# A change to a kernel

A Trainium2 kernel in raw Bass. Each change is traced through the code before it is run; then its result is given, and at the end why.

## The inputs

From the reference program:

~~~python
D_MODEL = 1024
BATCH = 1
SEQ = 1024
DEPTH = 1
N_META = 16
ATTN_WIDTH = D_MODEL // 2
SSM_WIDTH = D_MODEL - ATTN_WIDTH
N_ATTN_HEADS = 4
QK_DIM = ATTN_WIDTH // N_ATTN_HEADS // 2
V_DIM = 2 * QK_DIM
ROT_DIM = QK_DIM // 4
ROPE_THETA = 500000.0
SSM_GROUP = 16
N_SSM_GROUPS = SSM_WIDTH // SSM_GROUP
SSM_STATE = 64
D_FF = -(-8 * D_MODEL // (3 * 256)) * 256
Q_BLOCK = 128
EPS = 1e-6
QK_COLS = N_ATTN_HEADS * QK_DIM
V_COLS = N_ATTN_HEADS * V_DIM
IN_COLS = 4 * QK_COLS + V_COLS + SSM_WIDTH
_first_inputs = first_inputs
_narrow_inputs = first_inputs
D_PLE = 256
RET_HEAD_DIM = 128
RET_WIDTH = D_MODEL // 2
RET_HEADS = RET_WIDTH // RET_HEAD_DIM
RET_CHUNK = 128
RWKV_HEAD_DIM = 64
RWKV_WIDTH = D_MODEL - RET_WIDTH
RWKV_HEADS = RWKV_WIDTH // RWKV_HEAD_DIM
DECAY_LORA = 64
AAA_LORA = 64
GATE_LORA = 128
D_FF_2 = ((8 * D_MODEL + 3 * 256 - 1) // (3 * 256)) * 256
RET_COLS = 4 * RET_WIDTH
RWKV_COLS = 3 * RWKV_WIDTH + DECAY_LORA + AAA_LORA + GATE_LORA
def setup_inputs(seed=0):
    out = dict(first_inputs(seed))
    for name, value in second_inputs(seed + 1).items():
        if name != "x":
            out[name + "_2"] = value
    return out
def setup_inputs(seed=0):
    import zlib
    import numpy as np
    out = dict(_drawn_inputs(seed))
    spreads = {}
    factors = {}
    for name, (base, spread) in spreads.items():
        noise = np.random.default_rng([zlib.crc32(name.encode()), seed]).standard_normal(out[name].shape)
        drawn = base * np.exp(spread * noise) if base else spread * noise
        out[name] = __import__('jax').numpy.asarray(drawn.astype(out[name].dtype))
    for name, factor in factors.items():
        out[name] = (out[name] * factor).astype(out[name].dtype)
    return out
~~~

## The kernel

This version passes the check below. Parts that the changes do not touch are left out, as marked.

~~~python
import math
from contextlib import ExitStack
import numpy as np
import concourse.bass as bass
from concourse import mybir
F32, F32R, BF16 = mybir.dt.float32, mybir.dt.float32r, mybir.dt.bfloat16
ACT = mybir.ActivationFunctionType
ALU = mybir.AluOpType
X_AXIS = mybir.AxisListType.X
MUL, ADD, SUB = ALU.mult, ALU.add, ALU.subtract
P = 128
D = 1024
T = 1024
META = 16
L = META + T
KT = D // P
NT = T // P
BANK = 512
FF = 2816
FT = FF // P
EPS = 1e-6
HEADS, QK, VD = 4, 64, 128
ROT, THETA = QK // 4, 500000.0
LAM_INIT = 0.8 - 0.6 * math.exp(-0.3 * 0)
GROUPS, SG, SN = 32, 16, 64
OCT = 8
NOCT = L // OCT
BLOCKS, RUN = 10, NOCT // 10
PAIRS = GROUPS // 2
GB = 8
LAGS = OCT + 1
RH, RD = 4, 128
WH, WN = 8, 64
CH = 64
RW_TILES = 14
RW_ORDER = (12, 13) + tuple(range(12))
SLOTS = 6
U_SSM, U_V, U_QK, U_GLU, U_OUT = 0, 4, 8, 16, 18
# ... lines 39 to 48 left out
AT_W = AT_ACT + 2 * KT * L * 4
AT_CONST = AT_W + 2 * SLOTS * 4096
ARENA = AT_CONST + 7168
# ... lines 52 to 54 left out
    def post(self, ins, sem):
        ins.then_inc(sem, 1)
        self.given[sem.name] = self.given.get(sem.name, 0) + 1
        return self.given[sem.name]
    def give(self, ins, sem):
        self.eng.wait_ge(sem, self.post(ins, sem))
# ... lines 61 to 63 left out
def build(nc, t):
    place = lambda name, shape, dt, at: nc.alloc_sbuf_tensor_at(name, shape, dt, offset=at)
# ... lines 66 to 73 left out
    ones = place("ones", [P, P], F32, AT_CONST + 512)
# ... lines 75 to 79 left out
    eps_col = small[:, 255:256]
    ps = nc.alloc_psum_tensor("ps", [P, 8, BANK], F32)
# ... lines 82 to 86 left out
    AT_MIX = AT_KEEP + 4352
    AT_HEADS = ARENA + 33408
    AT_PROJ = AT_HEADS + 39168
    AT_OUT = AT_PROJ + 10496
    NEAR = META + BANK
# ... lines 92 to 100 left out
    w_hi_made, w_ready, unit_done = sem("w_hi_made"), sem("w_ready"), sem("unit_done")
    act_step, dve_step = sem("act_step"), sem("dve_step")
# ... lines 103 to 113 left out
    acts, ws = (act_hi, act_lo), (w_hi, w_lo)
# ... lines 115 to 123 left out
    FAR = [("u", m, s) for m in range(4) for s in (0, 2)] + [("u", m, 1) for m in range(4)] + [("v", i, 1) for i in range(HALF, NT)] + [("qk", m, 1) for m in range(8)]
    FAR_U = 12
    FAR_PIECES = sum(1 if s == 2 else 4 for _, _, s in FAR) + 1
# ... lines 127 to 136 left out
    def far_done(n):
        kind, m, _ = FAR[n]
# ... lines 139 to 143 left out
    TB, TG, TQ = 8, 4, 2
    u_in = place("u_in", [P, GROUPS, NOCT], F32, ARENA)
    xs = place("xs", [P, 2, PAIRS, NOCT + 1], F32, ARENA + 16640)
    tables_at = {}
    at = AT_HEADS
    for name, shape in (("ssm_vec", [P, 3, PAIRS]), ("wv", [P, 24, PAIRS]), ("b_t", [P, 2, PAIRS, SG]), ("c_t", [P, 2, PAIRS, SG]), ("c_n", [P, 2, PAIRS, SG]),
                        ("bb", [P, 2, PAIRS, SG]), ("pw", [P, 2, PAIRS, LAGS]), ("d_t", [P, PAIRS, SG]), ("ca", [P, 2, 2, TQ, LAGS, SG]),
                        ("cab", [P, 2, TQ * LAGS * SG]), ("g_t", [P, 2, 2, TQ, OCT, SG]), ("g_tmp", [P, 2, TQ * OCT * SG]), ("gt_out", [P, 2, TQ, 2, P]),
                        ("kd", [SG, TG, 2 * P])):
        tables_at[name] = place(f"{name}_s", shape, F32, at)
# ... lines 154 to 166 stand in the diff
    m_t = place("m_t", [P, TG, P], F32, AT_OUT + 4384)
    factors_ready = sem("factors_ready")
    ssm_landed = sem("ssm_landed")
    ca_ready, tables_stored, g_ready, g_turned, gt_ready = sem("ca_ready"), sem("tables_stored"), sem("g_ready"), sem("g_turned"), sem("gt_ready")
    kd_psum, kd_ready, ssm_s, ssm_x, ssm_scanned = (
        sem("kd_psum"), sem("kd_ready"), sem("ssm_s"), sem("ssm_x"), sem("ssm_scanned"))
    tab_landed = sem("tab_landed")
    y_psum, y_kept, y_landed = sem("y_psum"), sem("y_kept"), sem("y_landed")
    def attention_tiles(h, at):
        pairs, keys, tiles = 2 - h, META + BANK * (h + 1), HALF * (h + 1) + 1
        tiles_at = {}
        for name, shape, dt in (("q_pair", [P, pairs, 2, BANK], F32), ("k_pair", [P, pairs, 2, keys], F32), ("v_pair", [P, pairs, tiles, 2 * VD], F32),
                                ("e_br", [P, 2, 2, keys], F32), ("a_t", [P, tiles, P], F32), ("o_n", [P, 2, VD], F32), ("o_sq", [P, VD], BF16)):
# ... lines 180 to 187 left out
    o_normed, o_turned, o_hi, o_lo = sem("o_normed"), sem("o_turned"), sem("o_hi"), sem("o_lo")
    qk_landed, v_landed = sem("qk_landed"), sem("v_landed")
    HEAD_UNITS = HEADS * HALF
    ATT_STEPS = 1 + 4 * (HEAD_UNITS + 1)
# ... lines 192 to 201 left out
    def score_rows(h, u, br):
        n = (unit_of(h, u)[1] + 1) * P + META
# ... lines 204 to 215 stand in the diff
        sem("y_hi"), sem("y_lo"), sem("glu_psum"), sem("glu_sig"), sem("glu_sq"), sem("glu_sum"), sem("glu_root"),
        sem("glu_prod"), sem("glu_hi"), sem("glu_lo"))
# ... lines 218 to 333 left out
        sem(f"rw_{name}") for name in ("mm", "dve", "act", "pool", "norm", "turn", "rooted")]
# ... lines 335 to 369 left out
                [ff_unit(f, kind, m)] if part == 0 else [] for kind, m, part in FF_CHUNKS]
# ... lines 371 to 378 stand in the diff
                    + token_starts(range(U_PLE, U_PLE + 10)) + [[]] * NORM_STEPS)
    def spread(total, n):
        return [total * (k + 1) // n - total * k // n for k in range(n)]
    def fills(norm, proj, rest):
# ... lines 383 to 411 stand in the diff
                EVENTS[phase].append(("dense", len(ORDER)))
            done += n
        assert done == len(dense) and len(mix) == len(FILLS[phase])
    ORDER += [(1, u) for chunk in dense_starts for u in chunk]
    AT = {key: pos for pos, key in enumerate(ORDER)}
# ... lines 417 to 419 left out
    def _(sp):
        for pos, (_, u) in enumerate(ORDER):
            if pos >= SLOTS:
                sp.wait_ge(unit_done, pos - SLOTS + 1)
            sp.dma_start(w_raw[:, pos % SLOTS], t["weights"][u]).then_inc(w_landed[pos % SLOTS], 16)
    @block.gpsimd
    def _(pool):
        made = [0]
        def split_to(n):
            for pos in range(made[0], min(n, len(ORDER))):
                s = pos % SLOTS
                raw = w_raw[:, s]
                pool.wait_ge(w_landed[s], 16 * (pos // SLOTS + 1))
                pool.tensor_tensor(w_hi[:, s], raw, ones[:, 0:1].to_broadcast([P, 1024]), MUL).then_inc(w_hi_made, 1)
                pool.wait_ge(w_hi_made, pos + 1)
                pool.tensor_tensor(w_lo[:, s], raw, w_hi[:, s].bitcast(F32), SUB).then_inc(w_ready, 1)
                made[0] = pos + 1
        pool_given = {}
        def give(ins, sem, value=None):
            ins.then_inc(sem, 1)
            pool_given[sem.name] = pool_given.get(sem.name, 0) + 1
            assert value in (None, pool_given[sem.name])
            pool.wait_ge(sem, pool_given[sem.name])
        def mul(out, a, b, sem=pool_step, value=None, op=MUL):
            give(pool.tensor_tensor(out, a, b, op), sem, value)
# ... lines 445 to 489 left out
        def input_factors(b):
# ... lines 491 to 497 left out
            mul(second, back(1), inp(1))
            mul(g_t[:, b % 2, 0], first, second, op=SUB)
# ... lines 500 to 511 stand in the diff
            for side, started in EVENTS[phase]:
                split_to(started + 4)
# ... lines 514 to 517 left out
    def _(act):
        tally = Tally(act)
        give, post, take = tally.give, tally.post, tally.take
        loads = [0, 0, 0]
        stores = [0, 0, 0]
        def fn(out, in_, func, **kw):
            return act.activation(out, in_, func, **kw)
# ... lines 525 to 528 left out
        def load_row(c, n, into=row):
            g, rows, r0, _ = tiles_of(c)[n]
# ... lines 531 to 540 left out
        def spills_landed(*slots):
            for r in slots:
                act.wait_ge(spilled[r], 16 * spills[r])
# ... lines 544 to 601 left out
        def project_far():
            act.wait_ge(rope_done, ROPES)
            act.dma_start(rope[:, :, 0:BANK], t["rope"][:, :, NEAR:L]).then_inc(const_landed, 16)
            for n, (kind, m, s) in enumerate(FAR):
                if kind == "qk" and m >= 2:
                    store_far(m - 2)
                if s != 2:
# ... lines 609 to 614 stand in the diff
                    c0, c1 = SPANS[s]
                    o0, o1 = {0: (META // OCT, NEAR // OCT), 1: (0, BANK // OCT), 2: (0, META // OCT)}[s]
                    src = ps[:, n % 2, 0:c1 - c0].rearrange("p (c s) -> p c s", s=OCT)
                    give(fn(u_t[:, m % 2, :, o0:o1].rearrange("p s c -> p c s"), src, ACT.Copy), proj_kept)
                    if s:
                        first, last = (0, NEAR // OCT) if s == 2 else (NEAR // OCT, NOCT)
                        spill(t["u_scratch"][m][:, :, first:last], u_t[:, m % 2, :, 0:last - first], m % 2)
                elif kind == "v":
                    spills_landed(0)
                    act.wait_ge(*far_done(n))
# ... lines 625 to 634 stand in the diff
                    give(fn(qk_raw[:, m % 2, 0:BANK], ps[:, 0, :], ACT.Copy, scale=QK ** -0.5 if m < 4 else 1.0), proj_kept)
# ... lines 636 to 642 left out
        def load_ssm():
            for dst, name in ((ssm_vec[:, :, :], "ssm_vec"), (b_t[:, :, :, :], "ssm_b"), (c_t[:, :, :, :], "ssm_c"),
                              (glu_vec, "glu_vec")):
# ... lines 646 to 651 stand in the diff
            act.dma_start(ca2[:, :, :, :, :], t["ca_scratch"][b]).then_inc(tab_landed, 16)
            for s in range(OCT):
                act.dma_start(m_t[SG * s:SG * s + SG], t["kd_scratch"][:, TG * b:TG * b + TG, SG * (OCT - s):SG * (OCT - s) + P]).then_inc(tab_landed, 16)
        def ssm():
# ... lines 656 to 659 left out
            for b in range(TB):
# ... lines 661 to 671 left out
                act.dma_start(t["gt_scratch"][b], gt_out[:, b % 2]).then_inc(tables_stored, 16)
# ... lines 673 to 678 stand in the diff
                take(ssm_s)
                for ri in range(2):
                    give(fn(xs[:, ri, q, 1:NOCT + 1], ps[:, 2 + ri, 0:TQ * NOCT].rearrange("p (q c) -> p q c", q=TQ), ACT.Copy), ssm_x if ri else act_step)
# ... lines 682 to 688 stand in the diff
                spills_landed(1)
# ... lines 690 to 707 left out
        def exponent(h, u, br):
# ... lines 709 to 714 left out
            give(fn(attn[h]["e_br"][:, v % 2, br, 0:n], score_rows(h, u, br), ACT.Exp,
                    bias=small[:, col:col + 1], accum_out=small[:, col + 2:col + 3]), s_exp)
        def attention(h):
            if h == 0:
# ... lines 719 to 721 left out
                act.wait_ge(tables_stored, 16 * 3 * TB)
# ... lines 723 to 733 left out
            for u in range(HEAD_UNITS + 1):
                v, more = HEAD_UNITS * h + u, u < HEAD_UNITS
                for step in range(4):
# ... lines 737 to 754 left out
                    if h and u == 2 * HALF and step == 2:
# ... lines 756 to 761 stand in the diff
            c0 = (META + BANK * h) // OCT
            for m in range(4):
                for j in range(8):
                    act.dma_start(y_raw[SG * j:SG * j + SG, m], y_view[:, :, 8 * m + j, c0:c0 + BANK // OCT]).then_inc(y_landed, 16)
            yield
            act.wait_ge(y_landed, 16 * 32 * (h + 1))
            whole = lambda a, m: a[:, m].rearrange("p t c -> p (t c)")
            for m in range(4):
                give(fn(whole(y_raw, m), whole(y_raw, m), ACT.Gelu), act_step)
            for m in range(4):
                give(fn(yh[:, m], whole(y_raw, m), ACT.Copy), y_hi)
            yield
            for m in range(4):
                if m % 2:
# ... lines 776 to 786 stand in the diff
                act.wait_ge(glu_prod, 4 * (2 * h + 1) + m + 1)
                give(fn(act_hi[:, 4 + m, cols].rearrange("p (c t) -> p t c", t=OCT), y_raw[:, m], ACT.Copy), glu_hi)
            yield
        def mix_product(h):
            total = (acc_dense, acc_mix)[h]
            for j in range(2):
                for uu in range(4):
                    for k in range(HALF):
# ... lines 795 to 801 left out
                        if uu == 3:
                            if k < HALF - 1:
                                act.wait_ge(mix_psum, (HALF - 1) * (2 * h + j) + k + 1)
                            else:
                                act.wait_ge(unit_done, AT[h, U_OUT + 4 * j + 3] + 1)
# ... lines 807 to 1161 left out
        def last_product(h):
# ... lines 1163 to 1167 left out
            for j in range(2):
                for uu in range(5):
                    for k in range(HALF):
                        if uu == 3:
                            if k < HALF - 1:
                                act.wait_ge(gate_psum, (HALF - 1) * (2 * h + j) + k + 1)
                            else:
                                act.wait_ge(unit_done, AT[h, U_PLE + 5 * j + 3] + 1)
# ... lines 1176 to 1179 left out
        def dense_half(h):
            yield from out_product(h)
            yield from dense_norm(3, h)
            yield from feed_forward(1, h)
            yield from dense_norm(4, h)
# ... lines 1185 to 1191 stand in the diff
            yield from mix_product(h)
            yield from mix_norm(h)
# ... lines 1194 to 1197 left out
        act.wait_ge(ssm_landed, 16 * 6)
# ... lines 1199 to 1201 left out
        projection, states = project(), ssm()
        for side in PROJ_EVENTS:
# ... lines 1204 to 1214 stand in the diff
                next(mix if side == "mix" else dense)
            for gen in (mix, dense):
                for _ in gen:
                    pass
        for _ in dense_half(1):
# ... lines 1220 to 1223 left out
    def _(pe):
        tally = Tally(pe)
        post, take = tally.post, tally.take
# ... lines 1227 to 1254 left out
        def project_far():
            pe.wait_ge(proj_kept, len(PROJ))
            pe.wait_ge(rope_done, ROPES)
            for n, (kind, m, s) in enumerate(FAR):
                free = len(PROJ) + n - (kind != "qk")
                if n:
                    pe.wait_ge(proj_kept, free)
                for part in range(1 if s == 2 else 4):
                    if kind == "u":
                        far_inputs(n, m, s, part)
                    elif kind == "v":
                        far_values(n, m, part)
                    else:
                        dense_products(AT[1, U_QK + m], ps[:, 0, :], part, half_cols(1), 3)
                        if m and part == 1:
                            rotate_far(m - 1)
                    yield
            rotate_far(7)
            yield
# ... lines 1274 to 1308 left out
        def value_product(n, i):
            if i == 0:
                pe.wait_ge(w_ready, AT[0, U_V + 3] + 1)
            rows, c0 = (META, 0) if i == NT else (P, META + P * i)
            for k in range(KT):
# ... lines 1314 to 1317 left out
                if i == NT and k % 2:
                    mm.then_inc(unit_done, 1)
# ... lines 1320 to 1327 left out
        def ssm():
            yield
            for b in range(TB):
# ... lines 1331 to 1345 left out
                for n in range(TQ):
                    for ri in range(2):
                        mm = pe.transpose(ps[:, 6 + b % 2, P * (2 * n + ri):P * (2 * n + ri) + P], g_t[:, b % 2, ri, n].rearrange("p s h -> p (s h)"), ident[:, :])
# ... lines 1349 to 1356 stand in the diff
                for ri in range(2):
                    for n in range(TQ):
# ... lines 1359 to 1362 left out
                yield
# ... lines 1364 to 1370 stand in the diff
                    pe.wait_ge(y_kept, 2 * b)
# ... lines 1372 to 1395 left out
        def turn_weights(h, u, b):
# ... lines 1397 to 1405 left out
            else:
                if v:
                    pe.wait_ge(o_lo, v)
# ... lines 1409 to 1420 left out
        def attention(h):
            yield
            if h == 0:
                pe.wait_ge(kd_ready, TB)
                pe.wait_ge(gt_ready, TB)
            pe.wait_ge(qk_landed, 16 * 4 * (2 if h == 0 else 3))
            for u in range(HEAD_UNITS + 1):
                v, more = HEAD_UNITS * h + u, u < HEAD_UNITS
                for step in range(4):
                    if more and not late(h, u) and step < 2 - narrow(h, u):
                        scores(h, u, step)
                        if narrow(h, u):
                            scores(h, u, 1)
                    if u and step == 0:
                        turn_weights(h, u - 1, 0)
                    if u and step == 1:
                        for b in range(1, len(key_batches(unit_of(h, u - 1)[1])) + 1):
                            turn_weights(h, u - 1, b)
                    if u and step == 2:
                        if u == 1:
                            pe.wait_ge(v_landed, 16 * 2 * (2 if h == 0 else 3))
                        if h and u == 2 * HALF + 1:
                            pe.wait_ge(v_landed, 16 * 2 * 4)
                        weigh_values(h, u - 1)
                    if u and step == 3:
                        pe.wait_ge(o_normed, v)
                        post(pe.transpose(ps[:, 7, VD:2 * VD], attn[h]["o_n"][:, (v - 1) % 2], ident[:, :]), o_turned)
                    if late(h, u) and step >= 2:
                        if h and u == 2 * HALF and step == 2:
                            pe.wait_ge(qk_landed, 16 * 4 * 4)
                        if step == 2:
                            pe.wait_ge(at_ready, TURNS[v])
# ... lines 1453 to 1474 stand in the diff
        def mix_product(h):
            if h:
                pe.wait_ge(down_added, 2 * HALF * (FT // 2))
            else:
                pe.wait_ge(y_kept, 2 * TB)
                pe.wait_ge(proj_kept, len(PROJ) + len(FAR))
                pe.wait_ge(rope_done, ROPES + 8)
            for j in range(2):
                for uu in range(4):
                    if j == 0:
                        pe.wait_ge(*((o_lo, HEAD_UNITS * (h + 1)) if uu < 2 else (glu_lo, 4 * (h + 1))))
                    for k in range(HALF):
                        if j and uu == 0:
                            pe.wait_ge(mix_kept, 2 * HALF * h + k + 1)
                        token_product(AT[h, U_OUT + 4 * j + uu], k, uu, acts, tok_cols(HALF * h + k), (0, 3, 0), mix_psum)
                        yield
        def mix_norm(h):
            pe.wait_ge(mix_kept, 2 * HALF * (h + 1))
            yield from turn_rows(1, h)
        def turn_rows(c, h):
            gx, gt_ = rows_before(c, h), turns_before(c, h)
            for step in range(NORM_STEPS):
# ... lines 1497 to 1503 left out
                    post(mm, dense_turned)
# ... lines 1505 to 1511 stand in the diff
            yield from mix_product(h)
            yield from mix_norm(h)
            yield from feed_forward(0, h)
        def dense_products(pos, out, part, x, last):
            s = pos % SLOTS
            if part == 0:
                pe.wait_ge(w_ready, pos + 1)
# ... lines 1519 to 1521 left out
            if part == last:
                mm.then_inc(unit_done, 1)
# ... lines 1524 to 1535 left out
        def down(f, h, q, n):
            e = 2 * f + h
            k, j, done = n // 2, n % 2, 2 * HALF * (FT // 2 * e + q) + n
            if n == 0:
                pe.wait_ge(w_ready, AT[h, ff_unit(f, "down", 2 * q + 1)] + 1)
                pe.wait_ge(ff_lo, FT * e + 2 * q + 2)
            if done >= 2:
                pe.wait_ge(down_added, done - 1)
# ... lines 1544 to 1896 left out
        projection, states = project(), ssm()
        for side in PROJ_EVENTS:
# ... lines 1899 to 1909 stand in the diff
                next(mix if side == "mix" else dense)
# ... lines 1911 to 1913 left out
        for _ in dense_half(1):
            pass
    @block.vector
    def _(dve):
        tally = Tally(dve)
        give, post, take = tally.give, tally.post, tally.take
        def tt(out, a, b, op, signal=dve_step):
            give(dve.tensor_tensor(out, a, b, op), signal)
        def ts(out, a, s0, op0, s1=None, op1=None, signal=dve_step):
            give(dve.tensor_scalar(out, a, s0, s1, op0) if op1 is None else dve.tensor_scalar(out, a, s0, s1, op0, op1), signal)
        def stt(out, a, s, b, op0, op1, signal=dve_step):
            give(dve.scalar_tensor_tensor(out=out, in0=a, scalar=s, in1=b, op0=op0, op1=op1), signal)
        def inverse(out, a, signal=dve_step):
            give(dve.reciprocal(out, a), signal)
        def first_norm():
            tiles = tiles_of(0)
            dve.wait_ge(gain_landed, 16)
            for step in range(len(tiles) + 2):
                if 1 <= step <= len(tiles):
                    g, rows, _, _ = tiles[step - 1]
# ... lines 1934 to 1966 left out
        def project_far():
            for kind, m, s in FAR:
                if s != 2:
                    yield
                    yield
                if kind == "qk" and m:
                    rope_far(m - 1)
                if s != 2:
                    yield
                yield
            rope_far(7)
            yield
# ... lines 1979 to 2021 left out
        def attention(h):
            yield
            for u in range(HEAD_UNITS + 1):
                v, more = HEAD_UNITS * h + u, u < HEAD_UNITS
                for step in range(4):
                    if step == 0 and u and late(h, u - 1):
                        difference(h, u - 1)
                    if more and not late(h, u) and step < 2 - narrow(h, u):
                        row_maximum(h, u, step)
                        if narrow(h, u):
                            row_maximum(h, u, 1)
                    if step == 0 and u >= 2:
                        output_low(h, u - 2)
                    if u and step == 0:
                        keep_turned(h, u - 1, 0)
                    if u and step == 1:
                        for b in range(1, len(key_batches(unit_of(h, u - 1)[1])) + 1):
                            keep_turned(h, u - 1, b)
                    if more and step == 2 and not late(h, u):
                        difference(h, u)
                    if u and step == 3:
                        take(o_root)
                        r = small[:, 160 + (v - 1) % 2:161 + (v - 1) % 2]
                        stt(attn[h]["o_n"][:, (v - 1) % 2], ps[:, 7, 0:VD], r, sub_gain[:, :], MUL, MUL, o_normed)
                    if late(h, u) and step >= 2:
                        row_maximum(h, u, step - 2)
                    if u == HEAD_UNITS and step == 3:
                        output_low(h, u - 1)
                    yield
# ... lines 2051 to 2064 left out
        def discretise():
# ... lines 2066 to 2108 left out
            for n in (1, 2, 4):
                tmp = cab[:, :, 0:PAIRS * n].rearrange("p a (q h) -> p a q h", h=n)
# ... lines 2111 to 2116 left out
        def both_ways(table, power, signal):
            for ri in range(2):
                give(dve.tensor_copy(table[:, 0, ri], power[:, 0]), dve_step)
            ts(table[:, 1, 0], power[:, 1], -1.0, MUL)
            give(dve.tensor_copy(table[:, 1, 1], power[:, 1]), signal)
        def build_factors(b):
# ... lines 2123 to 2128 left out
            one, two = [cab[:, n].rearrange("p (q l h) -> p q l h", q=TQ, l=LAGS) for n in range(2)]
# ... lines 2130 to 2134 left out
            tt(ca[:, b % 2, 1], one, two, ADD, ca_ready)
        def run_powers():
# ... lines 2137 to 2178 stand in the diff
            build_factors(1)
            yield
# ... lines 2181 to 2184 left out
            for b in range(TB):
                yield
# ... lines 2187 to 2205 stand in the diff
                take(y_hi)
                tt(yl[:, m], whole(y_raw, m), yh[:, m].bitcast(F32), SUB, y_lo)
            yield
            for m in range(4):
# ... lines 2210 to 2215 stand in the diff
            for m in range(4):
                y = whole(y_raw, m)
                stt(y, y, glu_vec[:, 4 + m:5 + m], rinv[:, :], MUL, MUL, glu_prod)
            cols = slice(META + BANK * h, META + BANK * h + BANK)
            for m in range(4):
                take(glu_hi)
                turned = lambda a: a[:, 4 + m, cols].rearrange("p (c t) -> p t c", t=OCT)
                tt(turned(act_lo), y_raw[:, m], turned(act_hi).bitcast(F32), SUB, glu_lo)
            yield
# ... lines 2225 to 2244 left out
        def low_dense(h, k):
            take(dense_hi)
            for b in range(2):
                where = (slice(None), slice(4 * b, 4 * b + 4), tok_cols(HALF * h + k))
# ... lines 2249 to 2255 stand in the diff
            for n in range(8 * HALF):
                yield
            yield from mix_norm(h)
            yield from feed_forward(0, h)
        def residual_half(h):
# ... lines 2261 to 2263 left out
            for step in range(NORM_STEPS):
# ... lines 2265 to 2275 left out
                if step >= 2:
                    g, _, _, c0 = tiles[step - 2]
# ... lines 2278 to 2582 left out
        def last_product(h):
            take(p_hi_made)
            tt(p_parts[1][:, :, :], p_raw[:, :, :], p_parts[0][:, :, :].bitcast(F32), SUB, p_ready)
            for j in range(2):
                for uu in range(5):
                    for k in range(HALF):
                        if uu == 4:
# ... lines 2590 to 2592 left out
                            else:
                                dve.wait_ge(unit_done, AT[h, U_PLE + 5 * j + 4] + 1)
# ... lines 2595 to 2609 left out
        projection, states = project(), ssm()
        for side in PROJ_EVENTS:
# ... lines 2612 to 2622 stand in the diff
                next(mix if side == "mix" else dense)
# ... lines 2624 to 2626 left out
        for _ in dense_half(1):
            pass
    ctx.close()
def declare(nc, arrays):
    t = {k: nc.dram_tensor(k, a.shape, mybir.dt.from_np(a.dtype), kind="ExternalInput").ap() for k, a in arrays.items()}
    scratch = {"res": (T, D), "u_scratch": (4, P, OCT, NOCT), "qk_scratch": (8, P, L), "v_scratch": (NT + 1, P, HEADS * VD), "ca_scratch": (8, P, 2, 2, LAGS, SG), "gt_scratch": (8, P, 2, 2, P), "kd_scratch": (SG, GROUPS, 2 * P), "y_scratch": (P, GROUPS, NOCT),
               "rw": (24, P, T), "g_scratch": (NT, P, RH * RD)}
    for k, shape in scratch.items():
# ... lines 2635 to 2665 left out
    pos = np.arange(T, dtype=f)
# ... lines 2667 to 2763 left out
~~~

## The check

Each version is built for the chip and then run in the instruction-level simulator with its race detector on. The run must end, and the outputs must be finite and agree with the reference within bounds. A version can fail by a data race, a semaphore race, a deadlock, NaN or inf, wrong values, a read of memory that it has not written, or a refusal by the build. The simulator fills memory that was never written with NaN and refuses most reads of bytes that still belong to an earlier tile.

## Change 1, to the kernel above

~~~diff
--- before.py
+++ after.py
@@ -154,13 +154,12 @@
         at += 4 * math.prod(shape[1:])
     assert at <= AT_PROJ
     ssm_vec, wv, b_t, c_t, c_n, bb, pw, d_t, ca, cab, g_t, g_tmp, gt_out, kd = tables_at.values()
-    wx = place("wx", [P, 4, PAIRS], F32, AT_CONST + 6400)
     a_step = place("a_step", [P, 2, 2, PAIRS], F32, AT_CONST + 6144)
-    SCAN_PARTS = 11
+    SCAN_PARTS = 13
+    VECTOR_PAIRS = 10
     a_run = place("a_run", [P, 2, 2, PAIRS], F32, AT_OUT)
     px = place("px", [P, 2, PAIRS, RUN], F32, AT_OUT + 256)
-    local = place("local", [P, 2, 2, PAIRS, BLOCKS], F32, AT_OUT + 1920)
-    spread_tmp = place("spread_tmp", [P, 2, 4, BLOCKS - 1, RUN - 1], F32, AT_OUT + 1920)
+    scan_tmp = [place("scan_tmp_vector", [P, 2, 324], F32, AT_OUT + 1920), place("scan_tmp_pool", [P, 2, 216], F32, AT_OUT + 4512)]
     gt = place("gt", [P, 2, TQ, 2, P], F32, AT_OUT)
     yb = place("yb", [P, TG, NOCT], F32, AT_OUT)
     ca2 = place("ca2", [P, 2, TQ, LAGS, SG], F32, AT_OUT + 2080)
@@ -204,12 +203,15 @@
         first = 4 + br if narrow(h, u) else 4
         banks = (n + BANK - 1) // BANK
         return ps[:, first:first + banks, :].rearrange("p b n -> p (b n)")[:, 0:n]
-    y_raw = place("y_raw", [P, 4, OCT, BANK // OCT], F32, AT_MIX)
-    yh = place("yh", [P, 4, BANK], F32R, AT_MIX + 8192)
-    yl = place("yl", [P, 4, BANK], F32R, AT_MIX + 16384)
-    ysq = place("ysq", [P, 4, BANK], F32, AT_MIX + 24576)
-    sig = place("sig", [P, 4, BANK], F32, AT_MIX + 32768)
-    rinv = place("rinv", [P, BANK], F32, AT_MIX + 40960)
+    def glu_tiles(h):
+        at = (ARENA, AT_MIX)[h]
+        tiles_at = [place(f"y_raw_{h}", [P, 4, OCT, BANK // OCT], F32, at)]
+        for n, (name, dt) in enumerate((("yh", F32R), ("yl", F32R), ("ysq", F32), ("sig", F32))):
+            tiles_at.append(place(f"{name}_{h}", [P, 4, BANK], dt, at + 8192 * (n + 1 if h or n < 2 else 2 * n - 3)))
+        tiles_at.append(place(f"rinv_{h}", [P, BANK], F32, at + (40960 if h else 16384)))
+        return tiles_at
+    glu_at = [glu_tiles(0), glu_tiles(1)]
+    glu_bank = lambda h, m: 4 + m if h else 2 + m % 2
     glu_vec = small[:, 192:200]
     GLU_STEPS = 4
     y_hi, y_lo, glu_psum, glu_sig, glu_sq, glu_sum, glu_root, glu_prod, glu_hi, glu_lo = (
@@ -371,8 +373,7 @@
     def token_starts(us):
         return [[u] if i == 0 else [] for u in us for i in range(HALF)]
     NORM_STEPS, RET_STEPS, RW_STEPS = HALF + 2, 4 * HALF + 1, 14 * NT + 4
-    glu_starts = lambda h: [[], [(h, U_GLU), (h, U_GLU + 1)]] + [[]] * (GLU_STEPS - 2)
-    heads_starts = glu_starts(0) + [[]] * ATT_STEPS + glu_starts(1)
+    heads_starts = [[]] * (ATT_STEPS + 1) + [[U_GLU, U_GLU + 1]] + [[]] * (GLU_STEPS - 2)
     mix_starts = [[]] * NORM_STEPS + [[U_RW + m] for m in RW_ORDER] + [[u] for u in range(U_RET, U_RET + 16)] + [[]] * (RET_STEPS + RW_STEPS)
     first_starts = token_starts(range(U_OUT, U_OUT + 8)) + [[]] * NORM_STEPS + ff_starts(0)
     dense_starts = (token_starts(range(U_WO, U_WO + 8)) + [[]] * NORM_STEPS + ff_starts(1) + [[]] * NORM_STEPS
@@ -383,29 +384,30 @@
         ahead = norm + proj + [0] * 16 + [2] * RET_STEPS + [8, 5]
         return ahead + spread(rest - sum(ahead), RW_STEPS - 2)
     def fills_heads(ahead, through, rest):
-        return [ahead, 0, 0, 0] + [ahead] + spread(through - 2 * ahead, ATT_STEPS - 1) + [8, 4, 4, rest - through - 16]
+        return [ahead] + spread(through - ahead, ATT_STEPS - 1) + [8, 4, 4, rest - through - 16]
     FILLS = {1: fills_heads(8, 8 * HALF + NORM_STEPS + 224, len(first_starts)),
              2: fills([10, 8, 6, 6, 4, 4], [0] * RW_TILES, len(first_starts)),
              3: fills([5, 3, 3, 3, 8, 10], [1] * NORM_STEPS + [0] * (RW_TILES - NORM_STEPS), len(dense_starts))}
     PROJ_EVENTS = ["proj", "ssm"] + ["proj"] * 5 + ["ssm", "proj"] * TB + ["proj"] * 5
     assert PROJ_EVENTS.count("proj") == len(PROJ) + 2
     def head_events():
-        events, done = ["heads"] + ["far"] * 8, 8
-        extra = [[]] * 18 + [["ssm"]] * (TB + SCAN_PARTS + 2) + ([[]] * 3 + [["ssm"]]) * (TB - 1)
-        early = 14
+        events, done, early = ["heads"] + ["far"] * 8, 8, 14
+        states, scan, outputs = 13, 21, 38
+        at = [states + b for b in range(TB)] + [scan + n for n in range(SCAN_PARTS)] + [outputs - 1] + [outputs + 3 * b for b in range(TB)]
+        gated = (60, 63, 65, 67)
         for n in range(ATT_STEPS - 1):
             now = 8 + 2 * (n + 1) if n < early else min(FAR_PIECES, 8 + 2 * early + (FAR_PIECES - 8 - 2 * early) * (n + 1 - early) // (ATT_STEPS - 5 - early))
-            events += ["heads"] + ["far"] * (now - done) + (extra[n] if n < len(extra) else [])
+            events += ["heads"] + ["far"] * (now - done) + ["ssm"] * at.count(n) + ["glu"] * gated.count(n)
             done = now
-        assert done == FAR_PIECES and len(extra) <= ATT_STEPS - 1
+        assert done == FAR_PIECES and events.count("ssm") == TB + SCAN_PARTS + 1 + TB
         return events
     HEAD_EVENTS = head_events()
-    ORDER = [(0, u) for u in range(U_V, U_GLU)] + [(0, u) for u in range(U_V)] + [(1, u) for u in range(U_V, U_GLU)]
+    ORDER = [(0, u) for u in range(U_V, U_GLU)] + [(0, u) for u in range(U_V)] + [(1, u) for u in range(U_V, U_GLU)] + [(0, U_GLU), (0, U_GLU + 1)]
     EVENTS, PHASE_START = {}, {}
     for phase, h, mix, dense in ((1, 1, heads_starts, first_starts), (2, 0, mix_starts, first_starts), (3, 1, mix_starts, dense_starts)):
         EVENTS[phase], PHASE_START[phase], done = [], len(ORDER), 0
         for step, n in zip(mix, FILLS[phase]):
-            ORDER += [u if isinstance(u, tuple) else (h, u) for u in step]
+            ORDER += [(h, u) for u in step]
             EVENTS[phase].append(("mix", len(ORDER)))
             for chunk in dense[done:done + n]:
                 ORDER += [(1 - h, u) for u in chunk]
@@ -500,12 +502,57 @@
             mul(first, back(0), inp(1))
             mul(second, back(1), inp(0))
             mul(g_t[:, b % 2, 1], first, second, g_ready, b + 1, ADD)
+        own = slice(VECTOR_PAIRS, PAIRS)
+        owned = PAIRS - VECTOR_PAIRS
+        own_tmp = lambda n: [scan_tmp[1][:, a, 0:n] for a in range(2)]
+        def scan_within(steps):
+            x = xs[:, :, own, 1:NOCT + 1].rearrange("p r q (i j) -> p r q i j", j=RUN)
+            now, other = [a.rearrange("p (r q i) -> p r q i", r=2, q=owned) for a in own_tmp(2 * owned * BLOCKS)]
+            factor = lambda a: a_step[:, a, :, own].unsqueeze(3).to_broadcast([P, 2, owned, BLOCKS])
+            for j in steps:
+                mul(now, x[:, :, :, :, j - 1], factor(0))
+                mul(other, x[:, ::-1, :, :, j - 1], factor(1))
+                mul(now, now, other, op=ADD)
+                mul(x[:, :, :, :, j], x[:, :, :, :, j], now, op=ADD)
+        def scan_ends():
+            now, other = [a.rearrange("p (r q) -> p r q", r=2) for a in own_tmp(2 * owned)]
+            for i in range(1, BLOCKS):
+                before, end = RUN * i, RUN * i + RUN
+                mul(now, xs[:, :, own, before], a_run[:, 0, :, own])
+                mul(other, xs[:, ::-1, own, before], a_run[:, 1, :, own])
+                mul(now, now, other, op=ADD)
+                mul(xs[:, :, own, end], xs[:, :, own, end], now, op=ADD)
+        def scan_spread(q, last):
+            x = xs[:, :, q:q + 2, 1:NOCT + 1].rearrange("p r q (i j) -> p r q i j", j=RUN)
+            shape = [P, 2, BLOCKS - 1, RUN - 1]
+            end = lambda ri: x[:, ri, :, 0:BLOCKS - 1, RUN - 1].unsqueeze(3).to_broadcast(shape)
+            power = lambda ri: px[:, ri, q:q + 2, 0:RUN - 1].unsqueeze(2).to_broadcast(shape)
+            one, two = [a.rearrange("p (q i j) -> p q i j", q=2, i=BLOCKS - 1) for a in own_tmp(math.prod(shape[1:]))]
+            for ri in range(2):
+                out = x[:, ri, :, 1:BLOCKS, 0:RUN - 1]
+                mul(one, end(ri), power(0))
+                mul(two, end(1 - ri), power(1))
+                mul(one, one, two, op=ADD if ri else SUB)
+                if last and ri:
+                    pool.tensor_tensor(out, out, one, ADD).then_inc(ssm_scanned, 1)
+                else:
+                    mul(out, out, one, op=ADD)
         pool.wait_ge(const_landed, 16 * 5)
         split_to(6)
         pool.wait_ge(factors_ready, 1)
         for b in range(TB):
             input_factors(b)
             split_to(8 + b)
+        split_to(20)
+        pool.wait_ge(ssm_x, TB)
+        pool.wait_ge(factors_ready, 2)
+        for part in range(3):
+            scan_within(range(1 + 4 * part, 5 + 4 * part))
+            split_to(21 + part)
+        scan_ends()
+        for n in range(owned // 2):
+            scan_spread(VECTOR_PAIRS + 2 * n, n == owned // 2 - 1)
+            split_to(25 + n)
         split_to(PHASE_START[2] + 4)
         for phase, h in ((2, 0), (3, 1)):
             mix = mixing(h)
@@ -609,6 +656,8 @@
                     for part in range(3):
                         yield
                 if kind == "u":
+                    if s == 1 and m:
+                        load_inputs(m - 1)
                     if s != 2:
                         spills_landed(m % 2)
                     act.wait_ge(*far_done(n))
@@ -625,10 +674,7 @@
                     give(fn(v_o[:, :], ps[:, n % 2, :], ACT.Copy), proj_kept)
                     spill(t["v_scratch"][m], v_o[:, :], 0)
                     if n == FAR_U:
-                        spills_landed(0, 1)
-                        for e in range(OCT):
-                            act.dma_start(u_in[SG * e:SG * e + SG], t["u_scratch"][:, :, e, :].rearrange("m (g h) c -> h (m g) c", h=SG)).then_inc(ssm_landed, 16)
-                        load_input_factors(0)
+                        load_inputs(3)
                 else:
                     act.wait_ge(qk_stored[m % 2], 16 * (4 + m // 2))
                     act.wait_ge(*far_done(n))
@@ -646,6 +692,11 @@
                 act.dma_start(dst, t[name]).then_inc(ssm_landed, 16)
             for par in range(2):
                 act.dma_start(d_t[SN * par:SN * par + SG], t["ssm_d"][:, par:GROUPS:2]).then_inc(ssm_landed, 16)
+        def load_inputs(m):
+            spills_landed(m % 2)
+            act.wait_ge(ssm_landed, 16 * (6 + OCT * m))
+            for e in range(OCT):
+                act.dma_start(u_in[SG * e:SG * e + SG, 8 * m:8 * m + 8], t["u_scratch"][m, :, e, :].rearrange("(g h) c -> h g c", h=SG)).then_inc(ssm_landed, 16)
         def load_input_factors(b):
             act.dma_start(gt[:, b % 2], t["gt_scratch"][b]).then_inc(tab_landed, 16)
         def load_tables(b):
@@ -673,6 +724,9 @@
                 yield
             for b in range(TB):
                 q = slice(TQ * b, TQ * b + TQ)
+                if b == 0:
+                    spills_landed(0, 1)
+                    load_input_factors(0)
                 if b + 1 < TB:
                     act.wait_ge(tab_landed, 16 * (b + 1))
                     load_input_factors(b + 1)
@@ -682,7 +736,7 @@
                 yield
             for part in range(SCAN_PARTS):
                 yield
-            act.wait_ge(ssm_scanned, 1)
+            act.wait_ge(ssm_scanned, 2)
             load_tables(0)
             yield
             for b in range(TB):
@@ -756,6 +810,7 @@
                         load_values(1, 1)
                     yield
         def glu(h):
+            y_raw, yh, yl, ysq, sig, rinv = glu_at[h]
             if h == 0:
                 spills_landed(0, 1)
             y_view = t["y_scratch"].rearrange("(t h) g c -> h t g c", h=SG)
@@ -776,11 +831,11 @@
                     act.wait_ge(unit_done, AT[h, U_GLU + m // 2] + 1)
                 else:
                     take(glu_psum)
-                give(fn(sig[:, m], ps[:, 4 + m, :], ACT.Sigmoid, bias=glu_vec[:, m:m + 1]), glu_sig)
+                give(fn(sig[:, m], ps[:, glu_bank(h, m), :], ACT.Sigmoid, bias=glu_vec[:, m:m + 1]), glu_sig)
             act.preload_act_table_set("natural_log_exp_and_others")
             yield
             take(glu_sum)
-            give(fn(rinv[:, :], ps[:, 4, :], ACT.Ln, bias=eps_col, scale=1.0 / (4 * P)), act_step)
+            give(fn(rinv[:, :], ps[:, glu_bank(h, 0), :], ACT.Ln, bias=eps_col, scale=1.0 / (4 * P)), act_step)
             give(fn(rinv[:, :], rinv[:, :], ACT.Exp, scale=-0.5), glu_root)
             cols = slice(META + BANK * h, META + BANK * h + BANK)
             for m in range(4):
@@ -1185,7 +1240,6 @@
             yield from last_product(h)
             yield from dense_norm(5, h)
         def heads_half(h):
-            yield from glu(0)
             yield from attention(h)
             yield from glu(h)
         def first_dense(h):
@@ -1204,11 +1258,12 @@
             next(projection if side == "proj" else states)
         for _ in projection:
             pass
-        heads = attention(0)
-        far = project_far()
+        heads, far, gated = attention(0), project_far(), glu(0)
         for side in HEAD_EVENTS:
-            next({"heads": heads, "ssm": states, "far": far}[side])
+            next({"heads": heads, "ssm": states, "far": far, "glu": gated}[side])
         for _ in far:
+            pass
+        for _ in gated:
             pass
         for phase, mix, dense in ((1, heads_half(1), first_dense(0)), (2, mixing(0), first_dense(1)), (3, mixing(1), dense_half(0))):
             for side, _ in EVENTS[phase]:
@@ -1349,8 +1404,7 @@
                 post(mm, g_turned)
                 yield
             for b in range(TB):
-                if b == 0:
-                    pe.wait_ge(ssm_landed, 16 * (6 + OCT))
+                pe.wait_ge(ssm_landed, 16 * (6 + OCT * (b // 2 + 1)))
                 pe.wait_ge(tab_landed, 16 * (b + 1))
                 if b:
                     pe.wait_ge(ssm_x, b)
@@ -1364,7 +1418,7 @@
             for part in range(SCAN_PARTS):
                 yield
             yield
-            pe.wait_ge(ssm_scanned, 1)
+            pe.wait_ge(ssm_scanned, 2)
             for b in range(TB):
                 pe.wait_ge(tab_landed, 16 * (TB + 9 * (b + 1)))
                 if b:
@@ -1453,22 +1507,26 @@
                         scores(h, u, step - 2)
                     yield
         def glu(h):
+            y_raw, yh, yl, ysq, sig, rinv = glu_at[h]
             yield
             pe.wait_ge(y_lo, 4 * (h + 1))
-            pe.wait_ge(o_lo, HEAD_UNITS * (h + 1))
+            if h:
+                pe.wait_ge(o_lo, HEAD_UNITS * 2)
             for m in range(4):
                 pos = AT[h, U_GLU + m // 2]
                 pe.wait_ge(w_ready, pos + 1)
+                if h == 0 and m >= 2:
+                    pe.wait_ge(glu_sig, m - 1)
                 for k in range(4):
                     w0 = BANK * (m % 2) + P * k
                     for w, a in PASSES:
-                        mm = pe.matmul(ps[:, 4 + m, :], ws[w][:, pos % SLOTS, w0:w0 + P], (yh, yl)[a][:, k, :],
+                        mm = pe.matmul(ps[:, glu_bank(h, m), :], ws[w][:, pos % SLOTS, w0:w0 + P], (yh, yl)[a][:, k, :],
                                        start=(k, w, a) == (0, 0, 0), stop=(k, w, a) == (3, 1, 0))
                 post(mm, unit_done if m % 2 else glu_psum)
             yield
             for m in range(4):
                 pe.wait_ge(glu_sq, 4 * h + m + 1)
-                mm = pe.matmul(ps[:, 4, :], ones[:, :], ysq[:, m, :], start=m == 0, stop=m == 3)
+                mm = pe.matmul(ps[:, glu_bank(h, 0), :], ones[:, :], ysq[:, m, :], start=m == 0, stop=m == 3)
             post(mm, glu_sum)
             yield
             yield
@@ -1505,7 +1563,6 @@
                 yield
             pe.wait_ge(dense_ready, gt_ + HALF)
         def heads_half(h):
-            yield from glu(0)
             yield from attention(h)
             yield from glu(h)
         def first_dense(h):
@@ -1899,11 +1956,12 @@
             next(projection if side == "proj" else states)
         for _ in projection:
             pass
-        heads = attention(0)
-        far = project_far()
+        heads, far, gated = attention(0), project_far(), glu(0)
         for side in HEAD_EVENTS:
-            next({"heads": heads, "ssm": states, "far": far}[side])
+            next({"heads": heads, "ssm": states, "far": far, "glu": gated}[side])
         for _ in far:
+            pass
+        for _ in gated:
             pass
         for phase, mix, dense in ((1, heads_half(1), first_dense(0)), (2, mixing(0), first_dense(1)), (3, mixing(1), dense_half(0))):
             for side, _ in EVENTS[phase]:
@@ -2137,42 +2195,46 @@
             give(dve.tensor_copy(px[:, 0, :, 0], a_step[:, 0, 0]), dve_step)
             give(dve.tensor_copy(px[:, 1, :, 0], a_step[:, 1, 1]), dve_step)
             wide = lambda v, n: v.unsqueeze(2).to_broadcast([P, PAIRS, n])
-            scratch = local[:, :].rearrange("p a r q i -> p a (r q i)")
             for have, n in ((1, 1), (2, 2), (4, 4), (8, RUN - 8)):
-                tmp = scratch[:, :, 0:PAIRS * n].rearrange("p a (q h) -> p a q h", h=n)
+                tmp = scan_tmp[0][:, :, 0:PAIRS * n].rearrange("p a (q h) -> p a q h", h=n)
                 cmul(px[:, 0, :, have:have + n], px[:, 1, :, have:have + n], wide(px[:, 0, :, have - 1], n), wide(px[:, 1, :, have - 1], n),
                      px[:, 0, :, 0:n], px[:, 1, :, 0:n], tmp[:, 0], tmp[:, 1])
-            both_ways(a_run, px[:, :, :, RUN - 1], dve_step)
+            both_ways(a_run, px[:, :, :, RUN - 1], factors_ready)
         def scan_within(steps):
-            x = xs[:, :, :, 1:NOCT + 1].rearrange("p r q (i j) -> p r q i j", j=RUN)
-            now, other = local[:, 0], local[:, 1]
-            factor = lambda n: a_step[:, n].unsqueeze(3).to_broadcast([P, 2, PAIRS, BLOCKS])
+            n = VECTOR_PAIRS
+            x = xs[:, :, 0:n, 1:NOCT + 1].rearrange("p r q (i j) -> p r q i j", j=RUN)
+            now, other = [scan_tmp[0][:, a, 0:2 * n * BLOCKS].rearrange("p (r q i) -> p r q i", r=2, q=n) for a in range(2)]
+            factor = lambda a: a_step[:, a, :, 0:n].unsqueeze(3).to_broadcast([P, 2, n, BLOCKS])
             for j in steps:
                 tt(now, x[:, :, :, :, j - 1], factor(0), MUL)
                 tt(other, x[:, ::-1, :, :, j - 1], factor(1), MUL)
                 tt(now, now, other, ADD)
                 tt(x[:, :, :, :, j], x[:, :, :, :, j], now, ADD)
         def scan_ends(blocks):
-            now, other = wx[:, 0:2, :], wx[:, 2:4, :]
+            n = VECTOR_PAIRS
+            now, other = [scan_tmp[0][:, a, 0:2 * n].rearrange("p (r q) -> p r q", r=2) for a in range(2)]
             for i in blocks:
                 before, end = RUN * i, RUN * i + RUN
-                tt(now, xs[:, :, :, before], a_run[:, 0], MUL)
-                tt(other, xs[:, ::-1, :, before], a_run[:, 1], MUL)
+                tt(now, xs[:, :, 0:n, before], a_run[:, 0, :, 0:n], MUL)
+                tt(other, xs[:, ::-1, 0:n, before], a_run[:, 1, :, 0:n], MUL)
                 tt(now, now, other, ADD)
-                tt(xs[:, :, :, end], xs[:, :, :, end], now, ADD)
-        def scan_spread(part, signal):
-            q = slice(4 * part, 4 * part + 4)
+                tt(xs[:, :, 0:n, end], xs[:, :, 0:n, end], now, ADD)
+        def scan_spread(q0, q1, last):
+            q, shape = slice(q0, q1), [P, q1 - q0, BLOCKS - 1, RUN - 1]
             x = xs[:, :, q, 1:NOCT + 1].rearrange("p r q (i j) -> p r q i j", j=RUN)
-            shape = [P, 4, BLOCKS - 1, RUN - 1]
             end = lambda ri: x[:, ri, :, 0:BLOCKS - 1, RUN - 1].unsqueeze(3).to_broadcast(shape)
             power = lambda ri: px[:, ri, q, 0:RUN - 1].unsqueeze(2).to_broadcast(shape)
-            one, two = spread_tmp[:, 0], spread_tmp[:, 1]
+            size = math.prod(shape[1:])
+            one, two = [scan_tmp[0][:, a, 0:size].rearrange("p (q i j) -> p q i j", q=q1 - q0, i=BLOCKS - 1) for a in range(2)]
             for ri in range(2):
                 out = x[:, ri, :, 1:BLOCKS, 0:RUN - 1]
                 tt(one, end(ri), power(0), MUL)
                 tt(two, end(1 - ri), power(1), MUL)
                 tt(one, one, two, ADD if ri else SUB)
-                tt(out, out, one, ADD, signal if ri else dve_step)
+                if last and ri:
+                    post(dve.tensor_tensor(out, out, one, ADD), ssm_scanned)
+                else:
+                    tt(out, out, one, ADD)
         def ssm():
             discretise()
             build_factors(0)
@@ -2187,19 +2249,20 @@
             dve.wait_ge(ssm_x, TB)
             run_powers()
             yield
-            for part in range(4):
-                scan_within(range(1 + 3 * part, 4 + 3 * part))
+            for part in range(6):
+                scan_within(range(1 + 2 * part, 3 + 2 * part))
                 yield
             for blocks in (range(1, 6), range(6, BLOCKS)):
                 scan_ends(blocks)
                 yield
-            for part in range(4):
-                scan_spread(part, ssm_scanned if part == 3 else dve_step)
+            for q0, q1 in ((0, 3), (3, 6), (6, 8), (8, VECTOR_PAIRS)):
+                scan_spread(q0, q1, q1 == VECTOR_PAIRS)
                 yield
             yield
             for b in range(TB):
                 yield
         def glu(h):
+            y_raw, yh, yl, ysq, sig, rinv = glu_at[h]
             yield
             whole = lambda a, m: a[:, m].rearrange("p t c -> p (t c)")
             for m in range(4):
@@ -2210,6 +2273,8 @@
                 take(glu_sig)
                 y = whole(y_raw, m)
                 tt(y, y, sig[:, m], MUL, glu_prod)
+                if h == 0:
+                    dve.wait_ge(unit_done, AT[0, U_GLU + 1] + 1)
                 tt(ysq[:, m], y, y, MUL, glu_sq)
             yield
             take(glu_root)
@@ -2249,7 +2314,6 @@
                 tt(act_lo[where], ps[:, 2 * (k % 2) + b, :].rearrange("p (k n) -> p k n", k=4), act_hi[where].bitcast(F32), SUB,
                    dense_ready if b else dve_step)
         def heads_half(h):
-            yield from glu(0)
             yield from attention(h)
             yield from glu(h)
         def first_dense(h):
@@ -2612,11 +2676,12 @@
             next(projection if side == "proj" else states)
         for _ in projection:
             pass
-        heads = attention(0)
-        far = project_far()
+        heads, far, gated = attention(0), project_far(), glu(0)
         for side in HEAD_EVENTS:
-            next({"heads": heads, "ssm": states, "far": far}[side])
+            next({"heads": heads, "ssm": states, "far": far, "glu": gated}[side])
         for _ in far:
+            pass
+        for _ in gated:
             pass
         for phase, mix, dense in ((1, heads_half(1), first_dense(0)), (2, mixing(0), first_dense(1)), (3, mixing(1), dense_half(0))):
             for side, _ in EVENTS[phase]:
~~~

### Trace

1. The diff in order:
   - Scan scratch becomes `scan_tmp` at AT_OUT+1920 and +4512. `SCAN_PARTS` goes 11 to 13 and `VECTOR_PAIRS` is 10.
   - `glu_tiles(0)` moves to ARENA, with yh/ysq and yl/rinv aliased. `glu_bank(0, m)` becomes 2 + m%2.
   - `heads_starts`, `fills_heads`, `head_events` and `ORDER` put the GLU of half 0 inside attention(0).
   - Pool scans pairs 10..15, with `factors_ready` 2 and `ssm_scanned` 2.
   - ACT `load_inputs(m)` loads u_in in quarters and `load_input_factors(0)` moves. PE waits `ssm_landed` per quarter.
   - `glu` gains waits on `glu_sig` (PE) and `unit_done` (DVE) for h = 0, and the PE `o_lo` wait for h = 0 is dropped.
   - DVE scans pairs 0..9 and posts `ssm_scanned`.

2. Scan scratch. Vector: 2*324*4 = 2592, so 1920..4512. Pool: 2*216*4 = 1728, so 4512..6240. Largest uses are 3*9*12 = 324 and 2*9*12 = 216, while `scan_within` needs 200 and 120. px ends at 256+1664 = 1920. All fit exactly.

3. Do DVE and Pool touch each other's xs? The pairs are 0..9 and 10..15, with Pool spreads at 10, 12 and 14. Pool waits `ssm_x` 8 and `factors_ready` 2. The latter is posted on the last a_run copy, and the earlier px and a_run writes use `give`. Each Pool step of the scan but the last add waits on its own semaphore, which the Trainium skill (GPSIMD Engine Reference) asks for when another core's partitions are read. `ssm_scanned` gets one increment from each engine and is waited only at 2, so neither can stand in for the other. Closed.

4. Step counts. DVE: run_powers 1 + 6 + 2 + 4 = 13, equal to `SCAN_PARTS`. ssm events: 8 + 13 + 1 + 8 = 30, as asserted. Phase 1: ATT_STEPS = 1 + 4*17 = 69, so `heads_starts` has 70 + 1 + 2 = 73 and fills have 1 + 68 + 4 = 73. The weights start at index 70, the second step of glu(1). Consistent.

5. Quarter loads of u_in. FAR u pieces total 4*5 + 4*4 = 36, all done at n = 13. `load_inputs(0)`, (1) and (2) come inside them. `load_inputs(3)` comes with the 40th piece, at n = 18, while PE needs quarter 3 at b = 6, n = 19. Each load waits 16*(6+8m) before adding its 128, so PE's thresholds are met by exact totals. `spills_landed(m % 2)` covers u_scratch[m]. Closed.

6. Can Pool's weight splitting block the scan? ORDER has 12 + 4 + 12 + 2 = 30 entries before phase 1. Before the last spread Pool splits up to position 25, which needs `unit_done` 20, meaning the far V units. They finish at piece 52: 36 + 49*(n-13)//50 reaches 52 at n = 30. PE first waits for `ssm_scanned` about n = 38. No cycle.

7. Does the new `pe.wait_ge(glu_sig, m - 1)` deadlock? PE reaches it at n = 63, and ACT issues the sigmoids at n = 65. Far work reaches all 85 pieces at n = 63, before glu. At n = 64 and 65, u = 16 and `more` is false, so no exponent is pending. `o_turned` for unit 14 was posted at n = 63. ACT's lines 737 to 754 are left out, and nothing printed makes ACT need PE's later steps.

8. ARENA aliasing. y_raw_0 is 0..8192, yh and ysq 8192..16384, yl 16384..24576, sig 24576..32768, below AT_HEADS at 33408. Final u_in and xs reads end at n = 59. ACT's `spills_landed(0, 1)` before the y_raw DMAs follows the last y output. ysq over yh is closed by `dve.wait_ge(unit_done, AT[0, U_GLU + 1] + 1)`, that is 30. rinv over yl is closed by `take(glu_sum)`.

9. PSUM banks in glu(0). m = 0 and 2 use bank 2; m = 1 and 3 use bank 3. m = 2 waits `glu_sig` 1 and m = 3 waits 2. The sum goes into bank 2 after `glu_sq` 4, hence after all sigmoid reads. Inside glu this is ordered.

10. Who next writes bank 2 after `fn(rinv[:, :], ps[:, glu_bank(h, 0), :], ACT.Ln, ...)`? Previously this was bank 4, on the attention side. Phase 1 on PE begins with attention(1)'s bare `yield`, then eight dense pieces: `mix_product(0)` with uu = 0, k = 0..3 and uu = 1, k = 0..3. Four token tiles accumulate across uu, and each is reused at j = 1 only after `mix_kept` k + 1, so they hold four separate banks. Scores take 4..6 (1040 columns is three banks) and bank 7 holds turned outputs, which leaves 0..3. The bank index inside `token_product` is left out, but one tile of the four must be in bank 2.

11. Is that first write ordered after the Ln? Waits ahead of it: `y_kept` 16, `proj_kept`, `rope_done`, `w_ready`, and for uu < 2 only `o_lo` 16. `o_lo` 16 comes from DVE's `output_low(h, 15)` in the heads step n = 67, fed by ACT's heads step n = 67. The event list puts "glu" after "heads", so ACT issues the Ln after its o_hi copy. Hence `o_lo` 16 can be complete before the Ln reads bank 2. `w_ready` for position 30 rests on `unit_done` 25, earlier still. `proj_kept` ends with far at n = 63.

12. Could another printed wait cover it? `glu_lo` 4 would, as it follows `glu_root`, but `(o_lo, ...) if uu < 2 else (glu_lo, ...)` uses it only from uu = 2, after the tile in bank 2 was started at uu = 0. PE's remaining glu(0) steps are plain yields. PE's attention step 67 waits `o_normed` 16, whose root ACT also gives in the heads part, before its final glu step. Nothing printed makes PE wait for `glu_root` or anything later. The Trainium skill (PSUM page) says a TensorE write and a ScalarE read in one bank and quadrant must be kept apart, and that the hardware does not arbitrate.

13. Weighing. The scan split, quarter loads, aliases and step counts close. Left open are the hidden ACT heads lines (deadlock) and the hidden first ARENA use in the dense phase. The unordered pair met first is ACT's Ln read of bank 2 against PE's first mix_product write there. It rests on the deduced bank assignment, and the forecast is a data race.

Verdict before the run: it fails with a data race (chance of passing: 35 in 100).

### Result

The version failed with a data race.

~~~text
PsumBankConflict: PSUM bank conflict (core 0): PE WRITE(ps) and the earlier Activation READ(ps) both use PSUM bank 2, partitions 0-31, and nothing orders them: the earlier instruction is Activation instruction #492 and engine PE is only synchronized with Activation instructions through #491.
Prior Instruction I-4451 : ACT Activation wait:S[glu_psum]>=2 out=[dt.float32@sig_0_113_set+1024:[[2048, 128], [1, 512]]] in=[dt.float32@ps_set+1024:[[4096, 128], [1, 512]], dt.float32@small_58_set+194:[[256, 128], [1, 1]], 1, 0] func=ActivationFunctionType.Sigmoid  update:S[glu_sig]++1
Current Instruction I-9704 :  PE Matmult wait:S[glu_sq]>=1 out=[dt.float32@ps_set+1024:[[4096, 128], [1, 512]]] in=[dt.float32@ysq_0_112_set:[[2048, 128], [1, 512]], dt.float32@ones_55_set:[[128, 128], [1, 128]]] start_tensor_calc=True stop_tensor_calc=False tile_size=(128, 128) tile_position=(0, 0) 
~~~

## Trying a fix

The message pairs ACT instruction #492, the sigmoid of `m = 2` (output `sig_0` + 1024, source bank 2), with PE's first sum matmul, which waits `glu_sq` 1. Step 9 lets the sum enter bank 2 after `glu_sq` 4, but only its fourth matmul waits for that. `glu_sq` 1 follows sigmoid 0 and, through DVE's `unit_done` wait, the gate matmuls. PE's own `glu_sig` 2 reaches #491 only. The line `glu_bank = lambda h, m: 4 + m if h else 2 + m % 2` made `m = 2` share the sum's bank. A repair must put `glu_sig` 3 before the first sum matmul. The same sharing likely leaves the Ln read unordered against `mix_product(0)`, as steps 10 to 12 found; PE needs `glu_root` 1 before leaving `glu(0)`.

~~~diff
--- before.py
+++ after.py
@@ -1527,8 +1527,12 @@
             for m in range(4):
                 pe.wait_ge(glu_sq, 4 * h + m + 1)
+                if h == 0 and m == 0:
+                    pe.wait_ge(glu_sig, 3)
                 mm = pe.matmul(ps[:, glu_bank(h, 0), :], ones[:, :], ysq[:, m, :], start=m == 0, stop=m == 3)
             post(mm, glu_sum)
             yield
             yield
+            if h == 0:
+                pe.wait_ge(glu_root, 1)
         def mix_product(h):
             if h:
~~~

`glu_sig` 3 is posted when the third sigmoid ends, and that needs only matmuls PE has already issued. The `glu_root` wait runs when `gated` is drained, after PE has issued the sum and all of attention(0), so neither wait closes a cycle. Both reads of bank 2 then precede the next PE write. The remaining risk is a fault hidden so far: the left-out first use of ARENA in the dense phase, beside the half-0 tiles. Chance of passing: 77 in 100.

The patched version passed the check.

The pass confirms that the two added waits suffice together; the patched version was not run on a chip. `glu_sig` 3 is the exact count for the reported pair. It is not the only possible repair, as "must" above suggests: `glu_sq` 3, which DVE posts after taking the third sigmoid, would also order the pair if PE waited for it before the first sum matmul. The `glu_root` wait was tested by no run alone and rests on a guess at the bank index in the left-out `token_product`. It also holds back first `mix_product(0)` tiles outside bank 2, and it waits for the Exp after the Ln.

## Why change 1 failed

Two engines on one bank and quadrant need an order even when one only reads. The rule comes from the message and from the Trainium skill (PSUM page), which says that the hardware does not arbitrate.

Before the change the sum used bank 4, which of the four sigmoids only sigmoid 0 read, and the first `glu_sq` of the half implies that read. A chip would be exposed to a collision or to a sigmoid of overwritten data whenever the two overlap (not run).

The trace in hindsight. The forecast of a data race was right, but by a wrong cause: steps 10 to 13 named the Ln read against `mix_product`. Step 9 dismissed the reported pair and is false: "The sum goes into bank 2 after `glu_sq` 4, hence after all sigmoid reads". The wait is `4 * h + m + 1`, so the first sum matmul needs only `glu_sq` 1. For the same reason the last sentence of step 9, "Inside glu this is ordered", is false, and so is step 13 where it calls the Ln read against `mix_product` "The unordered pair met first": the reported pair lies earlier, inside `glu(0)`.

Steps 10 and 11 rested on the left-out body of `token_product` and on ACT's left-out attention lines. The patched version adds a wait for `glu_root` as well, so its pass does not tell whether that second suspicion was a real fault. It keeps the scan split and the quarter loads, which supports steps 3 to 6.

To carry over. When a change folds several outputs into fewer PSUM banks, recheck the first matmul of each reused bank against every earlier reader of it, using the exact semaphore values that its engine has waited for by that matmul rather than the loop's last value.
